# A change to a kernel

A Trainium2 kernel in raw Bass. Each change is traced through the code before it is run; then its result is given, and at the end why.

## The inputs

From the reference program:

~~~python
D_MODEL = 1024
BATCH = 1
SEQ = 2048
DEPTH = 1
C_CONV = 512
CONV_WIDTH = 31
N_HEADS = 8
HEAD_DIM = 64
H_IDX = 8
D_IDX = 64
TOPK_MAX = 256
Q_BLOCK = 128
D_FF = 2816
N_BRANCH = 2
RMS_EPS = 1e-6
LN_EPS = 1e-5
IN_SIZES = (2 * C_CONV, N_HEADS * HEAD_DIM, HEAD_DIM, HEAD_DIM, H_IDX * D_IDX, D_IDX, H_IDX, N_BRANCH * D_MODEL)
N_IN = 2 * C_CONV + N_HEADS * HEAD_DIM + 2 * HEAD_DIM + H_IDX * D_IDX + D_IDX + H_IDX + N_BRANCH * D_MODEL
kernel_name = "hybrid_conformer_conv_dsa_gated_block"
_drawn_inputs = setup_inputs
def setup_inputs(seed: int = 0) -> dict:
    key = jax.random.key(seed)
    ks = jax.random.split(key, 20)
    f32 = jnp.float32
    def nrm(k, shape, fan_in):
        return jax.random.normal(k, shape, f32) * (fan_in ** -0.5)
    def gain(k, shape):
        return 1.0 + 0.02 * jax.random.normal(k, shape, f32)
    return {
        "x": jax.random.normal(ks[0], (BATCH, SEQ, D_MODEL), f32),
        "norm_mix": gain(ks[1], (DEPTH, D_MODEL)),
        "w_in": nrm(ks[2], (DEPTH, D_MODEL, N_IN), D_MODEL),
        "b_gate": 0.02 * jax.random.normal(ks[3], (DEPTH, N_BRANCH * D_MODEL), f32),
        "conv_w": nrm(ks[4], (DEPTH, CONV_WIDTH, C_CONV), CONV_WIDTH),
        "conv_b": 0.02 * jax.random.normal(ks[5], (DEPTH, C_CONV), f32),
        "conv_ln_g": gain(ks[6], (DEPTH, C_CONV)),
        "conv_ln_b": 0.02 * jax.random.normal(ks[7], (DEPTH, C_CONV), f32),
        "w_conv_out": nrm(ks[8], (DEPTH, C_CONV, D_MODEL), C_CONV),
        "w_attn_out": nrm(ks[9], (DEPTH, N_HEADS * HEAD_DIM, D_MODEL), N_HEADS * HEAD_DIM),
        "w_out": nrm(ks[10], (DEPTH, D_MODEL, D_MODEL), D_MODEL),
        "norm_ffn": gain(ks[11], (DEPTH, D_MODEL)),
        "w_ffn_gate": nrm(ks[12], (DEPTH, D_MODEL, D_FF), D_MODEL),
        "w_ffn_up": nrm(ks[13], (DEPTH, D_MODEL, D_FF), D_MODEL),
        "w_ffn_down": nrm(ks[14], (DEPTH, D_FF, D_MODEL), D_FF),
        "norm_final": gain(ks[15], (D_MODEL,)),
    }
def setup_inputs(seed=0):
    import zlib
    import numpy as np
    out = dict(_drawn_inputs(seed))
    spreads = {}
    factors = {'b_gate': 8.0,
     'conv_b': 4.221,
     'conv_ln_g': 6.853,
     'conv_ln_b': 8.0,
     'norm_ffn': 4.074,
     'norm_final': 2.862}
    for name, (base, spread) in spreads.items():
        noise = np.random.default_rng([zlib.crc32(name.encode()), seed]).standard_normal(out[name].shape)
        drawn = base * np.exp(spread * noise) if base else spread * noise
        out[name] = __import__('jax').numpy.asarray(drawn.astype(out[name].dtype))
    for name, factor in factors.items():
        out[name] = (out[name] * factor).astype(out[name].dtype)
    return out
~~~

## The kernel

This version passes the check below. Parts that the changes do not touch are left out, as marked.

~~~python
import concourse.bass as bass
from concourse import mybir
from concourse.bass import ds
from contextlib import ExitStack
def build_block(nc, A):
    f32, f32r = mybir.dt.float32, mybir.dt.float32r
    i32 = mybir.dt.int32
    ALU, ACT, AX = mybir.AluOpType, mybir.ActivationFunctionType, mybir.AxisListType
    P = 128
    SEQ, D = A["x"].shape[1], A["x"].shape[2]
    CC = A["conv_b"].shape[1]
    TAPS = A["conv_w"].shape[1]
    DFF = A["w_ffn_gate"].shape[2]
    HEADS, DH, TOPK = 8, 64, 256
    RMS_EPS, LN_EPS = 1e-6, 1e-5
    ROWS = 512
    GROUPS = SEQ // ROWS
    RT = ROWS // P
    KD = D // P
    KC = CC // P
# ... lines 21 to 112 left out
    gb_dram = nc.dram_tensor("gate_b_scratch", (GROUPS, P, KD, ROWS), f32, kind="Internal").ap()
    ma_dram = nc.dram_tensor("conv_branch_scratch", (GROUPS, P, KD, ROWS), f32, kind="Internal").ap()
    x1_dram = nc.dram_tensor("x1_scratch", (GROUPS, P, RT, D), f32, kind="Internal").ap()
    kept_dram = nc.dram_tensor("split_weights_scratch", (KEPT, P, 2, 1024), f32, kind="Internal").ap()
    qs_dram = nc.dram_tensor("q_scratch", (GROUPS, P, HEADS, ROWS), f32, kind="Internal").ap()
    ctx = ExitStack()
    with ctx:
# ... lines 120 to 125 left out
        def sem(name):
            return ctx.enter_context(nc.semaphore(name))
        attn, HT = region(("attn", [P, 2 * KD * ROWS], f32), ("HT", [P, 2, KD, ROWS], f32r))
        GAIN = attn[:, 6 * ROWS:8 * ROWS]
        NY = attn[:, KD * ROWS:2 * KD * ROWS].rearrange("p (t d) -> p t d", t=RT)
        att = attn[:, 0:4 * ROWS].rearrange("p (j n) -> p j n", j=4)
        rsb = attn[:, 4 * ROWS:4 * ROWS + 2 * P].rearrange("p (s n) -> p s n", s=2)
        bcs = attn[:, 4 * ROWS + 2 * P:4 * ROWS + 4 * P].rearrange("p (s n) -> p s n", s=2)
        pvl = attn[0:DH, 5 * ROWS:6 * ROWS].rearrange("p (s n) -> p s n", s=2)
        probs, HF = region(("probs", [P, 4 * SEQ], f32), ("HF", [P, 2, KD, ROWS], f32r))
        XR, QS = region(("XR", [P, RT, D], f32), ("QS", [P, HEADS, ROWS], f32r))
        YS, QI = region(("YS", [P, RT, D], f32), ("QI", [P, HEADS, ROWS], f32r))
# ... lines 138 to 148 left out
        W_SIZE = KC * (ROWS + TAPS - 1) + KC * ROWS + KD * ROWS
        W, WR = region(("W", [P, W_SIZE], f32), ("WR", [P, W_SIZE], f32r))
        XA = W[:, 0:RT * D].rearrange("p (t d) -> p t d", t=RT)
        VECTORS = (RT + 2) * D
        GW = ROWS + TAPS - 1
        GLU = W[:, 0:KC * GW].rearrange("p (c n) -> p c n", c=KC)
        ACC = W[:, KC * GW:KC * GW + KC * ROWS].rearrange("p (c n) -> p c n", c=KC)
        SWISH = [WR[:, at:at + KC * ROWS].rearrange("p (c n) -> p c n", c=KC) for at in (0, KC * GW)]
        SGA = W[:, KC * GW + KC * ROWS:].rearrange("p (c n) -> p c n", c=KD)
        XF = W[:, KC * GW + KC * ROWS:].rearrange("p (t d) -> p t d", t=RT)
        SC = W[:, 0:RT * SEQ].rearrange("p (t n) -> p t n", t=RT)
        SC0 = probs[:, 0:RT * 2 * ROWS].rearrange("p (t n) -> p t n", t=RT)[:, :, ROWS:2 * ROWS]
        GB = W[:, 0:KD * ROWS].rearrange("p (c n) -> p c n", c=KD)
        MA = W[:, KD * ROWS:2 * KD * ROWS].rearrange("p (c n) -> p c n", c=KD)
        HIST = sb("HIST", [P, KC, TAPS - 1], f32)
        ident = sb("ident", [P, P], f32)
        meanm = sb("meanm", [P, P], f32)
        ones = sb("ones", [P, DH], f32)
        upper = sb("upper", [P, P], f32)
        flags, ties = region(("flags", [P, SEQ], mybir.dt.uint8), ("ties", [P, 2, 512], mybir.dt.float16))
        dist = sb("dist", [P, 512], mybir.dt.float16)
        vrow = W[0:44, VECTORS + CC:VECTORS + CC + P]
        vcol = sb("vcol", [P, 44], f32)
        cwrow = W[0:TAPS, VECTORS:VECTORS + CC]
        cw = sb("cw", [P, KC, 32], f32)
        wi = sb("wi", [P, RT, HEADS], f32)
        ssq = sb("ssq", [P, 4, 8], f32)
        m8 = sb("m8", [P, 8], f32)
        eps = sb("eps", [P, 1], f32)
        cand, flip = sb("cand", [P, RT], i32), sb("flip", [P, RT], i32)
        trial = sb("trial", [P, 32], i32)
        change, count, room = sb("change", [P, RT], i32), sb("count", [P, RT], f32), sb("room", [P, RT], f32)
        carry = sb("carry", [P, 1], f32)
        first_top = sb("first_top", [P, 2], f32)
        mx = sb("mx", [P, 4, 2], f32)
        den = sb("den", [P, 4, 2], f32)
        rs = sb("rs", [P, 2, 2], f32)
        PS = ctx.enter_context(nc.psum_tensor("PS", [P, 8, 512], f32))
        TAPSUM = PS[:, 4:8, :]
        V_MIX, V_FFN, V_BG, V_CB, V_LG, V_LB = 0, 8, 16, 32, 36, 40
        w_in_slot = [sem("w_arrived0"), sem("w_arrived1")]
        w_landed = [sem(f"split_landed{s}") for s in range(3)]
        w_kept = [sem("split_kept0"), sem("split_kept1")]
        w_hi, w_lo, w_used = sem("w_hi"), sem("w_lo"), sem("w_used")
        consts_in, consts_pool, vec_psum, vec_ready = sem("consts_in"), sem("consts_pool"), sem("vec_psum"), sem("vec_ready")
        dstep, gstep = sem("dve_step"), sem("pool_step")
        x_rows = [sem(f"x_row{t}") for t in range(RT)]
        x_in, ssq_done, rstd_done, sqrt_done = sem("x_in"), sem("ssq_done"), sem("rstd_done"), sem("sqrt_done")
# ... lines 197 to 203 stand in the diff
                                                                      sem("var_psum"), sem("ln_sqrt"), sem("ln_ready"))
        xc_ready, sw_done, sw_hi, sw_ready = sem("xc_ready"), sem("sw_done"), sem("sw_hi"), sem("sw_ready")
        gate_free, gb_stage, gb_out, ma_done, ma_out = sem("gate_free"), sem("gb_stage"), [sem("gb_out0"), sem("gb_out1")], sem("ma_done"), [sem("ma_out0"), sem("ma_out1")]
        qs_out, qs_first, qs_in = sem("qs_out"), sem("qs_first_rows_in"), [sem(f"qs_in{t}") for t in range(RT)]
        idx_psum, idx_relu, idx_sum, wi_psum, wi_copied = sem("idx_psum"), sem("idx_relu"), sem("idx_sum"), sem("wi_psum"), sem("wi_copied")
        bit_step, topk_done, dist_ready = sem("bit_step"), sem("topk_done"), sem("dist_ready")
        trial_ready, act_counted = sem("trial_ready"), sem("rows_counted_by_act")
        mark_step, marked0, marked, m0_ready, m_ready, s_psum, s_masked, exp_done = sem("mark_step"), sem("first_keys_marked"), sem("keys_marked"), sem("first_mask_ready"), sem("mask_ready"), sem("s_psum"), sem("scores_masked"), sem("exp_done")
        pt_psum, pt_hi, pt_ready, pt_used = sem("pt_psum"), sem("pt_hi"), sem("pt_ready"), sem("pt_used")
        rsb_ready, recip_done, pv_psum, bc_done, att_done = sem("rsb_ready"), sem("recip_done"), sem("pv_psum"), sem("bc_copied"), sem("att_done")
        att_summed = sem("att_summed")
        at_hi, at_ready = sem("at_hi"), sem("at_ready")
        gm_in, mg_sum, mg_hi, mg_ready = sem("gates_in"), sem("merged_sum"), sem("merged_hi"), sem("merged_ready")
        xr_in, wo_psum, x1_done, x1_out = sem("xr_in"), sem("wo_psum"), sem("x1_done"), sem("x1_out")
        x1_in, sg_done, up_done, h_prod, h_hi, h_ready = sem("x1_in"), sem("silu_done"), sem("up_copied"), sem("h_product"), sem("h_hi"), sem("h_ready")
        y_psum, y_copied, y_added, ny_done = sem("y_psum"), sem("y_copied"), sem("y_added"), sem("ny_done")
        gain_in, f_ssq, f_rstd, last_gained, f_gained, y_out = sem("gain_in"), sem("f_ssq"), sem("f_rstd"), sem("last_gained"), sem("f_gained"), sem("y_out")
        def norm_a(g):
            return max(0, 2 * g - 1)
        def norm_f(g):
            return min(2 * g + 2, 2 * GROUPS - 1)
        def ways(g):
            return (4, 2) if g < 2 else (2, 1)
        def prob(g, i, e):
            held = ways(g)[0]
            n = 2 * SEQ // held
            at = (i % held * 2 + e) * n
            return probs[:, at:at + n]
        def half_tiles(n):
            return min(n, 2 * ((n + 3) // 4))
        def slots(g):
            out, at = [], {}
            for i in range(PAIRS):
                n = RT * g + i // (HEADS // 2) + 1
                mid = half_tiles(n)
                for half, (a, z) in enumerate(((0, mid), (mid, n))):
                    at[i, half] = range(len(out), len(out) + (z - a + 1) // 2)
                    out += [(i, k, min(2, z - k)) for k in range(a, z, 2)]
# ... lines 242 to 279 left out
        def att_j(j):
            return att[:, j, 0:ROWS]
        block = ctx.enter_context(nc.Block())
        @block.sync
        def _(sp):
# ... lines 285 to 342 left out
            for ph, g in ORDER:
# ... lines 344 to 348 left out
                elif ph == "C":
                    if g > 0:
                        sp.wait_ge(qs_out, 16 * g)
                        for t in range(RT):
# ... lines 353 to 357 left out
                            sp.dma_start(QS[:, heads, cut:ROWS].bitcast(f32), qs_dram[g, :, heads, cut:ROWS]).then_inc(qs_in[t], 16)
# ... lines 359 to 396 left out
        def _(pool):
            steps = [0]
            def chained(ins):
                steps[0] += 1
                ins.then_inc(gstep, 1)
                pool.wait_ge(gstep, steps[0])
# ... lines 403 to 437 left out
            def masks(g, t):
                for s, w in units(RT * g + t):
                    pool.wait_ge(marked, MASK_BASE[g] + (t - 1) * (g + 1) + s // 512 + 1)
                    sc = keys(g, t, s, w)
                    chained(nc.gpsimd.tensor_scalar(sc, sc, -BIG, float(s - (RT * g + t) * P), ALU.mult, ALU.add))
                    if t >= 2:
                        pool.wait_ge(s_masked, part(g, HEADS // 2 * (t - 1), 0, 0))
                    nc.gpsimd.tensor_tensor(out=M[:, t % 2, s:s + w], in0=sc, in1=dist[:, 0:w], op=ALU.add).then_inc(m_ready, 1)
# ... lines 446 to 448 left out
            for ph, g in ORDER:
# ... lines 450 to 469 left out
                for n in PARTS:
# ... lines 471 to 481 left out
                    def add_row(i):
# ... lines 483 to 485 left out
                        nc.gpsimd.tensor_tensor(out=xr, in0=xr, in1=YS[:, t, 512 * half:512 * half + 512],
                                                op=ALU.add).then_inc(y_added, 1)
# ... lines 488 to 521 left out
                chained(nc.gpsimd.tensor_scalar(ms, ssq[:, 3, 0:4], 1.0 / D, RMS_EPS, ALU.mult, ALU.add))
# ... lines 523 to 526 left out
                chained(nc.gpsimd.tensor_scalar(t, t, -0.5, 1.5, ALU.mult, ALU.add))
                nc.gpsimd.tensor_tensor(out=y, in0=y, in1=t, op=ALU.mult).then_inc(f_rstd, 1)
        @block.scalar
        def _(act):
# ... lines 531 to 544 left out
            act.dma_start(vrow[V_CB:V_CB + 4, :], A["conv_b"][0].rearrange("(k p) -> k p", p=P)).then_inc(consts_in, 16)
# ... lines 546 to 563 left out
            def scale_third(first, src, dst):
                act.wait_ge(factors_ready, first + 1)
                nc.scalar.activation(dst[:, 2, :], src[:, 2, :], ACT.Copy, scale=ssq[:, 2, 2:3]).then_inc(third_scaled, 1)
            def roots(n, pair):
                act.wait_ge(ssq_done, RT * n + 2 * pair + 2)
                nc.scalar.activation(ssq[:, 2, 2 * pair:2 * pair + 2], ssq[:, 0, 2 * pair:2 * pair + 2], ACT.Sqrt, scale=1.0 / D,
                                     bias=eps[:, :]).then_inc(root_done, 1)
            def scale_rows(n, src, dst):
# ... lines 572 to 574 left out
                for t in range(RT):
                    nc.scalar.activation(dst[:, t, :], src[:, t, :], ACT.Copy, scale=ssq[:, 2, t:t + 1]).then_inc(xn_ready, 1)
            def transposed_hi(n, dst, vec, ks, bank0):
                for i, k in enumerate(ks):
                    act.wait_ge(xt_psum, KD * n + k + 1)
                    nc.scalar.activation(dst[:, 0, k, :], PS[:, bank0 + i, :], ACT.Copy,
                                         scale=vcol[:, vec + k:vec + k + 1]).then_inc(t_hi, 1)
            for ph, g in ORDER:
                c0 = BASE[ph, g]
                if ph == "A":
                    if g == 0:
# ... lines 586 to 592 left out
                        nc.scalar.activation(vcol[:, :], PS[:, 0, 0:44], ACT.Copy).then_inc(vec_ready, 1)
                        nc.scalar.activation(cw[:, :, 0:TAPS], PS[:, 1, 0:KC * 32].rearrange("p (c k) -> p c k", c=KC)[:, :, 0:TAPS],
# ... lines 595 to 598 left out
                    if g > 0:
                        act.wait_ge(x1_done, RT * g)
                        act.dma_start(x1_dram[g - 1], XR[:, :, :]).then_inc(x1_out, 16)
                        squares(norm_f(g - 1), XR)
                        act.wait_ge(ssq_done, RT * (norm_f(g - 1) + 1))
                    def q_copies(j):
# ... lines 605 to 611 left out
                        for e in range(2):
                            h = 2 * (j % 4) + e
                            scale = 2.0 ** (h + 1) * DH ** -0.5 if j < 4 else 1.0
                            nc.scalar.activation(dst[0:DH, h, :], PS[DH * e:DH * e + DH, q_bank(g, j), :], ACT.Copy,
                                                 scale=scale).then_inc(q_hi, 1)
                        hi(c + 2, c % 2)
                    def kv_copies(j):
# ... lines 619 to 622 left out
                        for e in range(2):
                            nc.scalar.activation(dst[DH * e:DH * e + DH, ROWS * g:ROWS * g + ROWS], PS[0:DH, bank, :],
                                                 ACT.Copy).then_inc(q_hi, 1)
                        nc.scalar.activation(TMP[:, 2 + j, :], PS[:, bank, :], ACT.Copy,
                                             scale=1.0 if j == 0 else HEADS ** -0.5).then_inc(kv_copied, 1)
                        hi(c + 2, c % 2)
                    def index_relus():
                        nonlocal idx_done
                        start = idx_done
                        for b in blocks(g):
                            if not picks(b):
                                continue
                            for h in range(HEADS):
                                for s, w in units(b):
                                    n = idx_done - start
                                    act.wait_ge(idx_psum, idx_done + 1)
                                    if idx_done >= 4:
                                        act.wait_ge(idx_sum, idx_done - 3)
                                    nc.scalar.activation(TMP[:, idx_done % 4, 0:w], PS[:, idx_bank(g, n), 0:w],
                                                         ACT.Relu, scale=DH ** -0.5).then_inc(idx_relu, 1)
                                    idx_done += 1
                                    if g == 1 and 3 * KD - 1 in woven_steps(g, n - 1):
                                        used(BASE["F", 0])
                                        hi(BASE["F", 0] + 2, 0)
                    if g == 0:
                        kv_copies(1)
                        for j in range(4, N_Q):
                            q_copies(j)
                        index_relus()
                        used(place_in(0, 0))
                        hi(place_in(0, 0) + 2, place_in(0, 0) % 2)
                        act.wait_ge(idx_sum, idx_done)
                    for c in range(KC):
                        at = c0 + place_in(g, 2 * c)
                        if g > 0 or c > 0:
                            used(at)
                            hi(at + 2, at % 2)
                        if KC * g + c >= 2:
                            act.wait_ge(glu_done, KC * g + c - 1)
                        nc.scalar.activation(TMP[:, c % 2, :], PS[:, conv_bank(g, 2 * c), :], ACT.Sigmoid).then_inc(sig_done, 1)
                        used(at + 1)
                        hi(at + 3, (at + 1) % 2)
                        if g > 0 and c == 0:
# ... lines 666 to 671 stand in the diff
                        kv_copies(j)
                    for d in range(KD):
                        c = c0 + A_GB + d
                        used(c)
                        s = d % 2
                        n_before = (g * KD + d) // 2
                        if n_before:
                            act.wait_ge(gb_out[s], 16 * n_before)
                        nc.scalar.activation(TMP[:, s, :], PS[:, (d + 2) % 4, :], ACT.Sigmoid,
                                             bias=vcol[:, V_BG + KD + d:V_BG + KD + d + 1]).then_inc(gb_stage, 1)
                        hi(c + 2, c % 2)
                        act.wait_ge(gb_stage, g * KD + d + 1)
                        act.dma_start(gb_dram[g, :, d, :], TMP[:, s, :]).then_inc(gb_out[s], 16)
                    act.wait_ge(kv_psum, g + 1)
                    nc.scalar.activation(VV[:, RT * g:RT * g + RT, 0, :],
                                         PS[:, 2, :].rearrange("p (t d) -> p t d", t=RT)[:, :, DH:2 * DH], ACT.Copy).then_inc(v_hi, 1)
                    for d in range(KD):
                        c = c0 + A_GA + d
                        used(c)
                        nc.scalar.activation(SGA[:, d, :], PS[:, d % 2, :], ACT.Sigmoid,
                                             bias=vcol[:, V_BG + d:V_BG + d + 1]).then_inc(gate_free, 1)
                        hi(c + 2, c % 2)
                        if d == LN_MEAN[g] - 1:
                            act.wait_ge(mean_psum, g + 1)
                            act.wait_ge(gb_out[0], 16 * (g + 1) * KD // 2)
                            act.wait_ge(gb_out[1], 16 * (g + 1) * KD // 2)
                            act.wait_ge(v_ready, g + 1)
                            for c in range(KC):
                                act.wait_ge(xc_ready, KC * g + c + 1)
                                nc.scalar.activation(TMP[:, c, :], ACC[:, c, :], ACT.Square).then_inc(sq_done, 1)
                        elif d == LN_VAR[g] - 1:
                            act.wait_ge(ln_sqrt, 2 * g + 1)
                            nc.scalar.activation(TMP[:, 1, :], TMP[:, 0, :], ACT.Sqrt).then_inc(ln_sqrt, 1)
                        elif d == KD - 2:
                            for c in range(KC):
                                act.wait_ge(ln_ready, KC * g + c + 1)
                                nc.scalar.activation(ACC[:, c, :], ACC[:, c, :], ACT.Silu, scale=vcol[:, V_LG + c:V_LG + c + 1],
                                                     bias=vcol[:, V_LB + c:V_LB + c + 1]).then_inc(sw_done, 1)
# ... lines 710 to 724 left out
                elif ph == "C":
# ... lines 726 to 738 left out
                    def spread_sums(n):
# ... lines 740 to 742 left out
                        for f in range(2):
                            nc.scalar.activation(rsb[:, n % 2, DH * f:DH * f + DH], ones[:, :], ACT.Copy,
                                                 scale=rs[:, n % 2, f:f + 1]).then_inc(rsb_ready, 1)
                    def exponential(i, e, k0, k1):
                        row = prob(g, i, e)[:, k0 * P:k1 * P]
                        total = den[:, i % held + (held if k0 else 0), e:e + 1]
                        nc.scalar.activation(row, row, ACT.Exp, bias=mx[:, i % held, e:e + 1], scale=-1.0,
# ... lines 750 to 812 left out
                    if g + 1 == GROUPS:
                        for t in range(RT):
                            act.wait_ge(x1_done, RT * g + t + 1)
                            square(norm_f(g), XR, t)
                            if t % 2:
                                roots(norm_f(g), t // 2)
                        act.wait_ge(mg_ready, KD * (g + 1))
                        scale_third(1, XR, XF)
                        transposed_hi(norm_f(g), HF, V_FFN, range(KD), 0)
                else:
# ... lines 823 to 829 left out
                    def count_rows():
# ... lines 831 to 834 left out
                        for t, seen in ((SPLIT, IH), (SPLIT + 1, IL)):
                            nc.scalar.activation(seen[:, 0:COUNT_ACT], SC[:, t, 0:COUNT_ACT], ACT.Sign, scale=-1.0,
                                                 bias=cand[:, t:t + 1].bitcast(f32), accum_out=count[:, t:t + 1]).then_inc(act_counted, 1)
# ... lines 838 to 894 left out
        def _(dve):
            steps = [0]
            def chained(ins):
                steps[0] += 1
                ins.then_inc(dstep, 1)
                dve.wait_ge(dstep, steps[0])
            turns, marks = [0], [0]
            idx_done, conv_n = 0, 0
            def rstd_rows(n):
                dve.wait_ge(ssq_done, RT * (n + 1))
                ms, y, t = ssq[:, 1, 0:4], ssq[:, 2, 0:4], m8[:, 0:4]
                nc.vector.tensor_scalar(ms, ssq[:, 0, 0:4], 1.0 / D, RMS_EPS, ALU.mult, ALU.add).then_inc(sqrt_done, 1)
# ... lines 907 to 910 left out
                chained(nc.vector.tensor_scalar(t, t, -0.5, 1.5, ALU.mult, ALU.add))
                nc.vector.tensor_tensor(out=y, in0=y, in1=t, op=ALU.mult).then_inc(rstd_done, 1)
            def factors(n, pair):
# ... lines 914 to 917 left out
                chained(nc.vector.tensor_scalar(ms, ssq[:, 0, at], 1.0 / D, RMS_EPS, ALU.mult, ALU.add))
# ... lines 919 to 922 left out
                chained(nc.vector.tensor_scalar(t, t, -0.5, 1.5, ALU.mult, ALU.add))
# ... lines 924 to 932 left out
            def transposed_lo(n, dst, vec, ks, bank0):
                for i, k in enumerate(ks):
                    dve.wait_ge(t_hi, n * KD + k + 1)
                    nc.vector.scalar_tensor_tensor(out=dst[:, 1, k, :], in0=PS[:, bank0 + i, :], scalar=vcol[:, vec + k:vec + k + 1],
                                                   in1=dst[:, 0, k, :].bitcast(f32), op0=ALU.mult,
                                                   op1=ALU.subtract).then_inc(t_ready, 1)
            MARKS = 4
            def mark(t, b, u, step):
# ... lines 941 to 948 left out
                if step == 0:
                    before = MASK_BASE[b // RT] + (t - 1) * (b // RT + 1) + u
                    if t == 0:
                        before = MASK_BASE[b // RT + 1] if marks_ahead(b // RT) else 0
                    if before:
                        dve.wait_ge(marked, before)
                    ins = nc.vector.tensor_scalar(tie, sc, kth, None, ALU.is_equal)
                elif step == 1:
                    ins = nc.vector.tensor_tensor_scan(rank, tie, tie, carry[:, 0:1] if u else 0.0, ALU.add, ALU.bypass)
                elif step == 2:
                    if u + 1 < len(units(b)):
                        chained(nc.vector.tensor_copy(carry[:, 0:1], rank[:, w - 1:w]))
                    ins = nc.vector.scalar_tensor_tensor(out=tie, in0=rank, scalar=room[:, t:t + 1], in1=tie, op0=ALU.is_le,
                                                         op1=ALU.mult)
                else:
                    nc.vector.scalar_tensor_tensor(out=sc, in0=sc, scalar=kth, in1=tie, op0=ALU.is_le,
                                                   op1=ALU.subtract).then_inc(marked if t > 0 else marked0, 1)
                    return
                ins.then_inc(mark_step, 1)
                marks[0] += 1
            def split_counts(g):
                return g + 1 == GROUPS
            def marks_ahead(g):
                return g > 0
            def first_mask(g):
                if g > 0:
                    dve.wait_ge(topk_done, g + 1)
                dve.wait_ge(dist_ready, g + 1)
                b = RT * g
                for u, (s, w) in enumerate(units(b)):
                    for step in range(MARKS):
                        mark(0, b, u, step)
                    if picks(b):
                        dve.wait_ge(marked0, g * (g + 1) // 2 + u)
                    sc = keys(g, 0, s, w)
                    chained(nc.vector.tensor_scalar(sc, sc, -BIG, float(s - b * P), ALU.mult, ALU.add))
                    nc.vector.tensor_tensor(out=M[:, 0, s:s + w], in0=sc, in1=dist[:, 0:w],
                                            op=ALU.add).then_inc(m0_ready, 1)
            def tap(k, out):
                nonlocal conv_n
                for c in range(KC):
                    dve.wait_ge(conv_step, KC * conv_n - KC + c + 1)
                    nc.vector.scalar_tensor_tensor(out=out[:, c, :], in0=GLU[:, c, k:k + ROWS], scalar=cw[:, c, k:k + 1],
                                                   in1=TAPSUM[:, c, :], op0=ALU.mult, op1=ALU.add).then_inc(conv_step, 1)
                conv_n += 1
            def taps(k0, k1):
                nonlocal conv_n
                with dve.Fori(0, k1 - k0) as i:
                    for c in range(KC):
                        dve.wait_ge(conv_step, KC * conv_n - KC + c + 1 + KC * i)
                        nc.vector.scalar_tensor_tensor(out=TAPSUM[:, c, :], in0=GLU[:, c, ds(k0 + i, ROWS)],
                                                       scalar=cw[:, c, ds(k0 + i, 1)], in1=TAPSUM[:, c, :], op0=ALU.mult,
                                                       op1=ALU.add).then_inc(conv_step, 1)
                conv_n += k1 - k0
            nc.vector.memset(eps[:, :], RMS_EPS).then_inc(eps_ready, 1)
            for i in range(31):
                nc.vector.memset(trial[:, i:i + 1], 1 << (30 - i))
            nc.vector.memset(trial[:, 31:32], 0)
            nc.vector.memset(HIST[:, :, :], 0.0).then_inc(q_free, 4)
            dve.wait_ge(q_free, 4)
            dve.wait_ge(consts_pool, 1)
            for ph, g in ORDER:
                c0 = BASE[ph, g]
                if ph == "A":
                    if g == 0:
                        scaled_pairs(0, XA, XA)
                        for c in range(2):
                            dve.wait_ge(w_in_slot[c], 16)
                            nc.vector.tensor_copy(WS[:, c, 0, :], RAW[:, c, :]).then_inc(w_hi, 1)
                        dve.wait_ge(vec_ready, 2)
                    transposed_lo(norm_a(g), HT, V_MIX, range(KD), 0)
# ... lines 1020 to 1026 stand in the diff
                        nc.vector.tensor_tensor(out=GLU[:, c, TAPS - 1:GW], in0=PS[:, conv_bank(g, 2 * c + 1), :], in1=TMP[:, c % 2, :],
                                                op=ALU.mult).then_inc(glu_done, 1)
                    def q_lo(j):
                        dst = QS if j < 4 else QI
                        for e in range(2):
                            h = 2 * (j % 4) + e
                            scale = 2.0 ** (h + 1) * DH ** -0.5 if j < 4 else 1.0
                            dve.wait_ge(q_hi, q_hi_at(g, j, e))
                            ins = nc.vector.scalar_tensor_tensor(out=dst[DH:2 * DH, h, :], in0=PS[DH * e:DH * e + DH, q_bank(g, j), :],
                                                                 scalar=scale, in1=dst[0:DH, h, :].bitcast(f32), op0=ALU.mult,
                                                                 op1=ALU.subtract)
                        ins.then_inc(q_free, 1)
                    def kv_lo(j):
                        hi_t, lo_t = (IH, IL) if j else (KH, KL)
                        dve.wait_ge(q_hi, kv_hi_at(g, j))
                        dve.wait_ge(kv_copied, 2 - j if g == 0 else 2 * g + j + 1)
                        for e in range(2):
                            cols = slice(ROWS * g, ROWS * g + ROWS)
                            ins = nc.vector.tensor_tensor(out=lo_t[DH * e:DH * e + DH, cols], in0=PS[0:DH, 0 if g == 0 else j, :],
                                                          in1=hi_t[0:DH, cols].bitcast(f32), op=ALU.subtract)
                        ins.then_inc(q_free, 1)
                    def index_rows():
                        nonlocal idx_done
                        for t, b in enumerate(blocks(g)):
                            n = (b + 1) * P
                            if t == 2 and g > 0:
                                for s in range(2):
                                    dve.wait_ge(ma_out[s], 16 * (g + 1) * KD // 2)
                            if not picks(b):
                                chained(nc.vector.memset(keys(g, t, 0, n), 0.0))
                                chained(nc.vector.tensor_scalar(keys(g, t, n - P, P), upper[:, :], 0.0, None, ALU.is_lt))
                                continue
                            nu = len(units(b))
                            for h in range(HEADS):
                                for u, (s, w) in enumerate(units(b)):
                                    dve.wait_ge(idx_relu, idx_done + 1)
                                    src = TMP[:, idx_done % 4, 0:w]
                                    if h == 0:
                                        nc.vector.tensor_scalar(keys(g, t, s, w), src, wi[:, t, h:h + 1], None,
                                                                ALU.mult).then_inc(idx_sum, 1)
                                    else:
                                        dve.wait_ge(idx_sum, idx_done - nu + 1)
                                        nc.vector.scalar_tensor_tensor(out=keys(g, t, s, w), in0=src, scalar=wi[:, t, h:h + 1],
                                                                       in1=keys(g, t, s, w), op0=ALU.mult,
                                                                       op1=ALU.add).then_inc(idx_sum, 1)
                                    idx_done += 1
                            dve.wait_ge(idx_sum, idx_done)
                            chained(nc.vector.tensor_tensor(out=keys(g, t, n - P, P), in0=keys(g, t, n - P, P), in1=upper[:, :], op=ALU.add))
# ... lines 1075 to 1079 left out
                    def count_rows(op, step):
                        for t, b in chosen:
                            n = (b + 1) * P
                            step(nc.vector.tensor_scalar(flags[:, 0:n], keys(g, t, 0, n), cand[:, t:t + 1].bitcast(f32), 0.0,
                                                         op, ALU.add, accum_out=count[:, t:t + 1]))
# ... lines 1085 to 1111 left out
                    def one_bit_split(i):
# ... lines 1113 to 1116 left out
                        for t in range(SPLIT):
                            turn(nc.vector.tensor_scalar(flags[:, 0:COUNT_DVE], SC[:, t, 0:COUNT_DVE], cand[:, t:t + 1].bitcast(f32), 0.0,
                                                         ALU.is_lt, ALU.add, accum_out=count[:, t:t + 1]))
# ... lines 1120 to 1126 left out
                    def raise_by_one():
# ... lines 1128 to 1131 left out
                        chained(nc.vector.tensor_scalar(low, low, 1.0, None, ALU.add))
                        chained(nc.vector.tensor_scalar(up, up, 0x7FFF0000, None, ALU.bitwise_and))
                        chained(nc.vector.tensor_scalar(more, low, 0x10000, None, ALU.bitwise_and))
                        chained(nc.vector.tensor_tensor(out=up, in0=up, in1=more, op=ALU.add))
                        chained(nc.vector.tensor_scalar(low, low, 0xFFFF, None, ALU.bitwise_and))
                        chained(nc.vector.tensor_tensor(out=up, in0=up, in1=low, op=ALU.bitwise_or))
                        chained(nc.vector.tensor_tensor(out=up, in0=up, in1=turned, op=ALU.bitwise_xor))
                        for t in range(SPLIT, RT):
                            n = (RT * g + t + 1) * P
                            chained(nc.vector.tensor_scalar(flags[:, 0:n], SC[:, t, 0:n], change[:, t - SPLIT:t - SPLIT + 1].bitcast(f32), 0.0,
                                                            ALU.is_ge, ALU.add, accum_out=count[:, t:t + 1]))
                        chained(nc.vector.tensor_scalar(more, count[:, SPLIT:RT], float(TOPK), -1.0, ALU.is_ge, ALU.mult))
                        chained(nc.vector.tensor_tensor(out=up, in0=up, in1=found, op=ALU.bitwise_xor))
                        chained(nc.vector.tensor_tensor(out=up, in0=up, in1=more, op=ALU.bitwise_and))
                        chained(nc.vector.tensor_tensor(out=found, in0=found, in1=up, op=ALU.bitwise_xor))
                    def search_end():
                        count_rows(ALU.is_gt, chained)
                        nc.vector.tensor_scalar(room[:, :], count[:, :], -1.0, float(TOPK), ALU.mult, ALU.add).then_inc(topk_done, 1)
                        if marks_ahead(g):
                            dve.wait_ge(topk_done, g + 1)
                            for t, b in enumerate(blocks(g)):
                                for u in range(len(units(b)) if t else 0):
                                    for step in range(MARKS):
                                        mark(t, b, u, step)
                    def search_turns(first, last):
                        for i in range(first, last):
                            turns[0] = 0
                            one_bit(i)
                    if g == 0:
                        kv_lo(1)
                        for j in range(4, N_Q):
                            q_lo(j)
                        dve.wait_ge(wi_psum, 1)
                        nc.vector.tensor_copy(wi[:, :, :], PS[:, 1, :].rearrange("p (t d) -> p t d", t=RT)[:, :, DH:DH + HEADS]).then_inc(wi_copied, 1)
                        dve.wait_ge(wi_copied, 1)
                        index_rows()
                        first_mask(0)
                        search_begin()
                    for c in range(KC):
                        if g == 0:
                            search_turns((0, 2, 6, 10)[c], (2, 6, 10, 14)[c])
                        glu(c)
                        if g > 0 and 1 <= c <= 2:
# ... lines 1175 to 1183 stand in the diff
                        for j in range(4):
                            q_lo(j)
                            tap(2 + j, TAPSUM)
                        tap(6, TAPSUM)
                        kv_lo(0)
                        taps(7, TAPS - 8)
                    else:
                        for j in range(N_Q):
                            q_lo(j)
                            tap(1 + j, TAPSUM)
                        for j in range(2):
                            kv_lo(j)
                        taps(1 + N_Q, TAPS - 8)
                    dve.wait_ge(kv_psum, g + 1)
                    dve.wait_ge(v_hi, g + 1)
                    if g > 0:
                        nc.vector.tensor_copy(wi[:, :, :], PS[:, 3, :].rearrange("p (t d) -> p t d", t=RT)[:, :, DH:DH + HEADS])
                    nc.vector.tensor_tensor(out=VV[:, RT * g:RT * g + RT, 1, :],
                                            in0=PS[:, 2, :].rearrange("p (t d) -> p t d", t=RT)[:, :, DH:2 * DH],
                                            in1=VV[:, RT * g:RT * g + RT, 0, :].bitcast(f32), op=ALU.subtract).then_inc(v_ready, 1)
                    taps(TAPS - 8, TAPS - 1)
                    tap(TAPS - 1, ACC)
                    dve.wait_ge(conv_step, KC * conv_n)
                    nc.vector.memset(m8[:, :], 0.0).then_inc(acc_ready, 1)
                    if g == 0:
                        search_turns(14, 18)
                    dve.wait_ge(mean_psum, g + 1)
                    for c in range(KC):
                        nc.vector.tensor_tensor(out=ACC[:, c, :], in0=ACC[:, c, :], in1=PS[:, 2, :],
                                                op=ALU.subtract).then_inc(xc_ready, 1)
                    if g == 0:
                        search_turns(18, 20)
                    dve.wait_ge(var_psum, g + 1)
                    nc.vector.tensor_scalar(TMP[:, 0, :], PS[:, 3, :], LN_EPS, None, ALU.add).then_inc(ln_sqrt, 1)
                    dve.wait_ge(ln_sqrt, 2 * g + 2)
                    ms, y, t = TMP[:, 0, :], TMP[:, 1, :], TMP[:, 2, :]
                    chained(nc.vector.reciprocal(y, y))
                    chained(nc.vector.tensor_tensor(out=t, in0=y, in1=y, op=ALU.mult))
                    chained(nc.vector.tensor_tensor(out=t, in0=t, in1=ms, op=ALU.mult))
                    chained(nc.vector.tensor_scalar(t, t, -0.5, 1.5, ALU.mult, ALU.add))
# ... lines 1224 to 1253 left out
                elif ph == "C":
# ... lines 1255 to 1257 left out
                    def weigh(k):
# ... lines 1259 to 1264 left out
                        for e in range(2):
                            ins = nc.vector.tensor_tensor(out=att[DH * e:DH * e + DH, j, t * P:(t + 1) * P],
                                                          in0=PS[0:DH, 6 + n % 2, e * P:(e + 1) * P],
                                                          in1=pvl[:, n % 2, e * P:(e + 1) * P], op=ALU.add)
                        ins.then_inc(att_summed, 1)
                    for i in range(PAIRS + lag):
# ... lines 1271 to 1273 left out
                        for e in range(2):
# ... lines 1275 to 1284 left out
                            for v, ks in woven(g, i, e, lag, at):
                                if v is not None:
# ... lines 1287 to 1293 left out
                                    nc.vector.tensor_tensor_reduce(out=prob(g, i, e)[:, s:s + w], in0=score_bank(r)[:, 0:w],
                                                                   in1=M[:, b % RT % 2, s:s + w].bitcast(f32), scale=-2.0 ** -(h + 1),
                                                                   scalar=low, op0=ALU.add, op1=ALU.min, accum_out=out).then_inc(s_masked, 1)
# ... lines 1297 to 1306 left out
                            if i >= lag:
                                if e == 0:
# ... lines 1309 to 1313 left out
                                    if halved(g):
                                        chained(nc.vector.tensor_tensor(out=rs[:, n % 2, :], in0=total, in1=den[:, (i - lag) % held + held, :],
                                                                        op=ALU.add))
# ... lines 1317 to 1332 left out
                    for d in range(KD):
                        dve.wait_ge(w_used, c0 + d // 2 + 1)
                        chained(nc.vector.tensor_tensor(out=GB[:, d, :], in0=PS[:, d % 4, :], in1=GB[:, d, :], op=ALU.mult))
                        nc.vector.tensor_tensor(out=GB[:, d, :], in0=GB[:, d, :], in1=MA[:, d, :], op=ALU.add).then_inc(mg_sum, 1)
# ... lines 1337 to 1346 left out
                    for t in range(RT):
# ... lines 1348 to 1351 left out
                        nc.vector.tensor_tensor(out=XR[:, t, :], in0=PS[:, 2 * t:2 * t + 2, :].rearrange("p a n -> p (a n)"),
                                                in1=XR[:, t, :], op=ALU.add).then_inc(x1_done, 1)
                    if g + 1 == GROUPS:
                        scaled_pairs(norm_f(g), XR, XF)
                        transposed_lo(norm_f(g), HF, V_FFN, range(KD), 0)
                else:
# ... lines 1358 to 1360 left out
                    for t in range(RT):
# ... lines 1362 to 1365 left out
                        nc.vector.tensor_tensor(out=NY[:, t, :], in0=PS[:, 2 * t:2 * t + 2, :].rearrange("p a n -> p (a n)"),
                                                in1=XR[:, t, :], op=ALU.add).then_inc(ny_done, 1)
# ... lines 1368 to 1374 left out
        def _(pe):
# ... lines 1376 to 1446 left out
            for c in range(KC):
                ins = nc.tensor.transpose(PS[:, 1, 32 * c:32 * c + TAPS], cwrow[:, c * P:(c + 1) * P], ident[0:TAPS, 0:TAPS])
            ins.then_inc(vec_psum, 1)
            idx_done, h_done = 0, 0
            for ph, g in ORDER:
                c0 = BASE[ph, g]
                if ph == "A":
# ... lines 1454 to 1493 left out
                    if g == 0:
                        col_chunk(c0, 0, HT, t_ready, 0)
# ... lines 1496 to 1505 left out
                    for c in range(KC):
                        for e in range(1 if g == 0 and c == 0 else 0, 2):
                            if g > 0:
                                pe.wait_ge(glu_done, KC * g + c - 1)
                            elif c == 2:
                                pe.wait_ge(idx_relu, idx_done)
                            col_chunk(c0 + place_in(g, 2 * c + e), conv_bank(g, 2 * c + e), HT, t_ready if g > 0 and c == 0 and e == 0 else None,
                                      KD * norm_a(g))
                        if g > 0 and 1 <= c <= 2:
                            for k in range(4 * c - 4, 4 * c):
                                if c == 2:
                                    pe.wait_ge(t_ready, KD * norm_f(g - 1) + k - 3)
                                transposed(norm_f(g - 1), XF, k, 4 + k % 4)
                    if g > 0:
                        pe.wait_ge(t_ready, KD * (norm_f(g - 1) + 1))
                    for u in range(4):
                        pe.wait_ge(glu_done, KC * g + (3 if u < 2 else 4))
# ... lines 1523 to 1574 left out
                elif ph == "C":
# ... lines 1576 to 1649 left out
                    if g + 1 == GROUPS:
                        pe.wait_ge(x1_done, RT * (g + 1))
                        transposed_pairs(norm_f(g), XR, XF)
                else:
                    if g == GROUPS - 1:
                        pe.wait_ge(t_ready, KD * (norm_f(g) + 1))
# ... lines 1656 to 1695 left out
~~~

## The check

Each version is built for the chip and then run in the instruction-level simulator with its race detector on. The run must end, and the outputs must be finite and agree with the reference within bounds. A version can fail by a data race, a semaphore race, a deadlock, NaN or inf, wrong values, a read of memory that it has not written, or a refusal by the build. The simulator fills memory that was never written with NaN and refuses most reads of bytes that still belong to an earlier tile.

## Change 1, to the kernel above

~~~diff
--- before.py
+++ after.py
@@ -197,7 +197,7 @@
         eps_ready, root_done, diag_ready = sem("eps_ready"), sem("root_done"), sem("scaled_identity_ready")
         factors_ready, third_scaled, fourth_scaled = sem("factors_ready"), sem("third_row_scaled"), sem("fourth_row_scaled")
         xn_ready, xt_psum, t_hi, t_ready = sem("xn_ready"), sem("xt_psum"), sem("t_hi"), sem("t_ready")
-        sig_done, glu_done, conv_step = sem("sig_done"), sem("glu_done"), sem("conv_step")
+        hist_back, sig_done, glu_done, conv_step = sem("history_copied_back"), sem("sig_done"), sem("glu_done"), sem("conv_step")
         q_hi, q_free = sem("q_hi"), sem("q_free")
         kv_copied, kv_psum, v_hi, v_ready = sem("kv_copied"), sem("kv_psum"), sem("v_hi"), sem("v_ready")
         acc_ready, mean_psum, sq_done, var_psum, ln_sqrt, ln_ready = (sem("acc_ready"), sem("mean_psum"), sem("sq_done"),
@@ -666,6 +666,11 @@
                             scale_rows(norm_f(g - 1), XR, XF)
                         elif g > 0 and c <= 2:
                             transposed_hi(norm_f(g - 1), HF, V_FFN, range(4 * c - 4, 4 * c), 4)
+                    for c in range(KC):
+                        act.wait_ge(hist_back, g + 1)
+                        act.wait_ge(glu_done, KC * g + c + 1)
+                        nc.scalar.activation(TAPSUM[:, c, :], GLU[:, c, 0:ROWS], ACT.Identity, scale=cw[:, c, 0:1],
+                                             bias=vcol[:, V_CB + c:V_CB + c + 1]).then_inc(conv_step, 1)
                     for j in range(4 if g == 0 else N_Q):
                         q_copies(j)
                     for j in range(1 if g == 0 else 2):
@@ -1020,7 +1025,8 @@
                     if g > 0:
                         rstd_rows(norm_f(g - 1))
                     dve.wait_ge(xt_psum, KD * (norm_a(g) + 1))
-                    chained(nc.vector.tensor_copy(GLU[:, :, 0:TAPS - 1], HIST[:, :, :]))
+                    nc.vector.tensor_copy(GLU[:, :, 0:TAPS - 1], HIST[:, :, :]).then_inc(hist_back, 1)
+                    dve.wait_ge(hist_back, g + 1)
                     def glu(c):
                         dve.wait_ge(w_used, c0 + place_in(g, 2 * c + 1) + 1)
                         dve.wait_ge(sig_done, KC * g + c + 1)
@@ -1175,9 +1181,6 @@
                             transposed_lo(norm_f(g - 1), HF, V_FFN, range(4 * c - 4, 4 * c), 4)
                     dve.wait_ge(glu_done, KC * (g + 1))
                     nc.vector.tensor_copy(HIST[:, :, :], GLU[:, :, ROWS:GW])
-                    for c in range(KC):
-                        nc.vector.tensor_scalar(TAPSUM[:, c, :], GLU[:, c, 0:ROWS], cw[:, c, 0:1],
-                                                vcol[:, V_CB + c:V_CB + c + 1], ALU.mult, ALU.add).then_inc(conv_step, 1)
                     conv_n += 1
                     if g == 0:
                         tap(1, TAPSUM)
~~~

### Trace

1. Hunks in order.
 - A semaphore `hist_back` is created.
 - ACT gains, per group, four `activation(TAPSUM[:, c, :], GLU[:, c, 0:ROWS], ACT.Identity, ...)`. Each waits on `hist_back` and `glu_done` and increments `conv_step`. They stand after the conv loop and before `q_copies`, and touch PSUM banks 4 to 7, W (GLU), cw and vcol.
 - On DVE the copy HIST to GLU changes from `chained` (dstep) to an increment of `hist_back` with a wait on it.
 - DVE's four tap-0 `tensor_scalar` instructions, which incremented `conv_step`, are removed. `conv_n += 1` stays.

2. `hist_back`: one increment per group from one DVE copy; DVE waits g+1 and ACT waits g+1. At g=0 the value is 1, at g=3 it is 4. Each `chained` call advances `steps` with its own increment, so dropping one call leaves dstep consistent. This hunk is sound.

3. Legality of the new ACT instruction. The Trainium skill's ScalarE page gives `func(scale * in + bias)` with [128,1] pointer operands, and its PSUM page allows 4-byte ScalarE writes. GLU is fp32, the output is [128, 512] in one bank, and cw and vcol are [P,1] slices. ACT itself wrote vcol and the cw taps at g=0; the Trainium skill warns that issue order need not make such a same-engine read safe, but ACT has since waited on `glu_done`, and DVE had waited `vec_ready` 2 before any `glu`. So both are written and visible.

4. Could it deadlock? ACT c=3 needs `glu_done` 4g+4. DVE `glu(3)` needs `sig_done` 4g+4 and `w_used`, both produced before ACT's new loop. DVE's first tap needs ACT's `conv_step`, and ACT needs nothing from DVE after `glu(3)`. No cycle shows.

5. GLU reads: `GLU[:, c, 0:ROWS]` spans the history columns (`hist_back`) and columns from TAPS-1 (`glu_done` at 4g+c+1, incremented only by DVE in c order). Both writes are covered.

6. Now `conv_step`. Its increments formerly all came from DVE, in one order. Is a count still proof of a particular instruction? After `conv_n += 1` at g=0, conv_n = 1, and `tap(1, TAPSUM)` runs `dve.wait_ge(conv_step, KC * conv_n - KC + c + 1)`: thresholds 1, 2, 3, 4. Each tap ends in `.then_inc(conv_step, 1)`. ACT's c=0..3 also add 1 each.
 - c=0: the wait for 1 can be met only by ACT c=0. Sound.
 - Tap c=0 on DVE then increments. The value 2 can be ACT c=0 plus DVE tap c=0, or ACT c=0 plus ACT c=1.
 - c=1: the wait for 2 can therefore pass with ACT c=1 unfinished. Tap c=1 would then read bank 5 before its seed is written.
 - c=3: the wait for 4 passes with, say, ACT c=0..2 plus one DVE tap, while ACT c=3 still writes bank 7.

7. Does another wait close step 6? Before `tap(1)`, DVE waits `glu_done` 4(g+1), which is DVE's own semaphore, and does the HIST copy. Neither says anything of ACT. ACT c=3 cannot even start before `glu_done` reaches 4, the same moment DVE is released. At g=0 nothing stands between: `tap(1, TAPSUM)` precedes `for j in range(4): q_lo(j)`.
 The suspicion stands: increments from two engines, unordered, can meet one wait. For g>0, `q_lo(0)` precedes `tap(1)`, and its `q_hi` wait follows all four ACT seeds in ACT's queue, which is strict FIFO, so the later groups are much better protected. Group 0 has no such cover.

8. Remaining place: banks 4 to 7 at g>0. DVE order is `glu(1)`, `transposed_lo` k=0..3, `glu(2)`, `transposed_lo` k=4..7 (reading banks 4..7), `glu(3)`. ACT's seed c=0 waits only `hist_back` g+1 and `glu_done` 4g+1, both reached before those reads; sigmoid c=3 adds only 4g+2 and PE's `w_used`. No printed ACT wait is on `t_ready`. Only c=3 (4g+4) follows the reads. So seeds into banks 4, 5 and 6 are unordered with DVE's reads of them: a data race and a bank conflict, from g=1 on. The removed DVE code stood behind `dve.wait_ge(glu_done, KC * (g + 1))`, after `glu(3)`, which closed this.

9. `conv_bank(0, ...)` and `idx_bank` are left out, so overlap with TAPSUM at g=0 cannot be judged.

10. Weighing: two faults, each independent of the other. The ambiguous `conv_step` wait is met first, at g=0 in `tap(1)`, on every schedule as a matter of ordering; the unordered bank access follows at g=1. The forecast is a semaphore race, with a data-race report as the nearest alternative.

Verdict before the run: it fails with a semaphore race (chance of passing: 4 in 100).

### Result

The version failed with a semaphore race.

~~~text
SemaphoreRace: DVE (I-7851) waits for semaphore $137 conv_step >= 2, which can be met by Activation (I-2618) (incremented it to 2) and also by DVE (I-7849) (incremented it to 5): on hardware the wait may pass after either.
~~~

## Trying a fix

Step 6 found this: DVE's wait for 2 in `tap(1, TAPSUM)` is met by ACT's second seed or DVE's own first tap. DVE must first see all four seeds, 4 * `conv_n`. Step 8's early seeds also need `glu_done` at 4(g+1), behind `transposed_lo`.

~~~diff
--- before.py
+++ after.py
@@ -669,5 +669,5 @@
                     for c in range(KC):
                         act.wait_ge(hist_back, g + 1)
-                        act.wait_ge(glu_done, KC * g + c + 1)
+                        act.wait_ge(glu_done, KC * (g + 1))
                         nc.scalar.activation(TAPSUM[:, c, :], GLU[:, c, 0:ROWS], ACT.Identity, scale=cw[:, c, 0:1],
                                              bias=vcol[:, V_CB + c:V_CB + c + 1]).then_inc(conv_step, 1)
@@ -1183,4 +1183,5 @@
                     nc.vector.tensor_copy(HIST[:, :, :], GLU[:, :, ROWS:GW])
                     conv_n += 1
+                    dve.wait_ge(conv_step, KC * conv_n)
                     if g == 0:
                         tap(1, TAPSUM)
~~~

The new DVE wait counts 4 at g=0 and 128 at g=1, every earlier tap plus four seeds, so each later DVE increment follows the counted ones. The stronger ACT wait puts all seeds behind the reads of banks 4 to 7. ACT has already supplied all that `glu(3)` needs, so no cycle appears. The left-out bank maps are the remaining risk, small because the seeds again follow every `glu`. Chance of passing: 90 in 100.

The patched version passed the check.

The pass confirms the two waits together; the `glu_done` hunk was not tested alone, and the patched version was not run on a chip. The patch cures the race but adds order: every seed waits for all four `glu` products, and DVE's first tap for all four seeds. "also need `glu_done` at 4(g+1)" is too strong: for step 8's reads a `t_ready` wait at g>0, as PE has, would do.

## Why change 1 failed

A wait is safe from an increment that it did not count and that could help meet it only if that increment is ordered after the wait or after the counted increments; at g=0 nothing ordered DVE's tap after ACT's later seeds. Before the change DVE alone incremented `conv_step`, in program order.

A chip could be harmed (not run): DVE could read a bank while ACT seeds it, a collision that the Trainium skill's PSUM page calls an error, mostly with wrong read data.

The trace in hindsight. Steps 6 and 7 decided it, and both hold.

Step 8 names the waits of sigmoid c=3 rightly, but it is false that they leave all of DVE's reads unordered with the seeds: before its c=3 chunks PE waits `t_ready` up to `KD * norm_f(g - 1) + 4`, so `w_used` also orders DVE's first four reads. Its race is real for the second batch, k=4..7, in banks 4 to 6. The failing run did not report it; the patched version lacks it, through `act.wait_ge(glu_done, KC * (g + 1))`.

Step 9 rested on left-out lines. The patched version puts the seeds of g=0 behind every `glu` as well, as before the change, so its pass does not settle whether they could start earlier.

To carry over. When an instruction moves to another engine but keeps incrementing a counting semaphore, check for each wait on that count whether an increment that it does not count, from either engine, could help meet it without being ordered after the wait or after the counted increments, and which accesses to the same memory its place on the old engine, behind that engine's waits, had kept apart.
